# Adaptive-norm transformer layer with fox attention, mLSTM mixers and gated feed-forward

A Trainium2 kernel in Tile, and a series of changes to it. Each change is traced through the code, then its result is given.

The kernel keeps most activations feature-major and splits each operand of `gemm` into a rounded `F32R` part and a remainder, so that `gemm` adds three products per block in PSUM. `ada` turns each conditioning unit into a column group of `mod`, which later scales, shifts and gates the sublayers. The feed-forward network runs over six `GROUPS` of hidden blocks, first for columns 0 to 511 and then for the other 544; `up` computes a block directly, while `sup` uses block sums of `w_gu` that `sums` prepares in the DRAM tensors `dp`. Pools of tagged slots hold all tiles, and the framework derives every semaphore from the order in which the code accesses them.

## The inputs

The reference program's inputs, by name, type and shape:

~~~text
x_prompt: float32 [1, 1024, 1024]
x_sample: float32 [1, 32, 1024]
cache_fox_k: float32 [1, 1, 256, 8, 64]
cache_fox_v: float32 [1, 1, 256, 8, 64]
cache_fox_logf: float32 [1, 1, 256, 8]
state_mlstm_C: float32 [1, 1, 4, 64, 64]
state_mlstm_n: float32 [1, 1, 4, 64]
state_mlstm_m: float32 [1, 1, 4]
c_prompt: float32 [1, 1024]
c_sample: float32 [1, 1024]
w_ada: float32 [1, 1024, 6144]
b_ada: float32 [1, 6144]
w_in: float32 [1, 1024, 3088]
b_mlstm_i: float32 [1, 4]
b_mlstm_f: float32 [1, 4]
mlstm_norm_g: float32 [1, 256]
b_fox_f: float32 [1, 8]
gmlp_ln_g: float32 [1, 256]
gmlp_ln_b: float32 [1, 256]
gmlp_ws: float32 [1, 4, 128, 128]
gmlp_bs: float32 [1, 4, 128]
w_o: float32 [1, 1024, 1024]
ln1_g: float32 [1, 1024]
ln1_b: float32 [1, 1024]
w_gate: float32 [1, 1024, 2816]
w_up: float32 [1, 1024, 2816]
w_down: float32 [1, 2816, 1024]
ln2_g: float32 [1, 1024]
ln2_b: float32 [1, 1024]
~~~

## The kernel

This version passes the check below. Parts that the changes do not touch are left out, as marked.

~~~python
from contextlib import ExitStack
import concourse.bass as bass
import concourse.tile as tile
from concourse import mybir
from concourse.masks import make_identity, make_upper_triangular
F32 = mybir.dt.float32
F32R = mybir.dt.float32r
AF = mybir.ActivationFunctionType
ALU = mybir.AluOpType
AX = mybir.AxisListType
PSUM = bass.MemoryType.PSUM
DRAM = bass.MemoryType.DRAM
P = 128
D = 1024
KT = 8
S = 1024
T = 1056
NS = 32
PAST = 256
GO = (0, 512)
GN = (512, 544)
QD = 2
MM = (((0, 256), (256, 512)), ((0, 272), (272, 544)))
GROUPS = ((0, 3), (3, 3), (6, 4), (10, 4), (14, 4), (18, 4))
WOB = 5
UPF = 0
LWE = 1
NB = (3, 2, 2)
PRE = 4
T1 = (1, 1, 0, 2)
XB, AB = (3, 3)
HPA = 200
HPU = 3000
MLB = (1, 3, 5, 6, 7)
RESE = "pp"
ORDER = "q0 f0 q1 a f1 a q2 f2 k0 k1p s a q3 f3 a v q4 f4 a q5 f5 o a m0 q6 f6 a m1 q7 m2 f7 a m3"
GENG = (0, 1, 1, 0)
FC = (((0, 512),), MM[1])
FP = (0, 1)
MX1 = (2, 1, 1, 1, 3, 2)
RAW = 3
WB = 3
FF = 22
SJ = 3
SJ0 = 4
SE0 = 18
SIL = 1
TS = 1
ALPHA = 2.0 ** 0.25
LN_EPS = 1e-5
HN_EPS = 1e-6
NEG = -1e30
def weave(*parts):
    parts = list(parts)
    while parts:
        for p in list(parts):
            if next(p, parts) is parts:
                parts.remove(p)
def f(ap):
    return ap.bitcast(F32)
class Kernel:
    def __init__(self, ctx, tc, d):
        self.ctx, self.tc, self.nc, self.d = ctx, tc, tc.nc, d
        self.n = 0
        self.adabufs = 2
        self.phase = "start"
    def pool(self, name, bufs=1, ctx=None, **kw):
        if "space" not in kw:
            kw["reuse_waits"] = "tile"
        return (ctx or self.ctx).enter_context(self.tc.tile_pool(name=name, bufs=bufs, **kw))
    def t(self, pool, shape, dt=F32, tag=None, bufs=None):
        self.n += 1
        kw = {} if bufs is None else {"bufs": bufs}
        return pool.tile(shape, dt, tag=tag, name=f"{self.phase}_{tag}_{self.n}", **kw)
    def load(self, out, in_):
        self.lastload = self.nc.sync.dma_start(out, in_)
        return self.lastload
    def store(self, out, in_):
        self.nc.sync.dma_start(out, in_)
    def weights(self, src, nk, ncol, eng=None, loaded=None):
        nc = self.nc
        out = []
        step = min(nk, 1056 // ncol)
        for k0 in range(0, nk, step):
            w = step * ncol
            if loaded:
                raw = loaded[k0 // step]
            else:
                raw = self.t(self.wp, [P, 1056], F32, "raw", RAW)
                self.lastraw = self.load(raw[:, :w], src[:, k0 * ncol:k0 * ncol + w])
            hi = self.t(self.wp, [P, 1056], F32R, "whi", WB)
            lo = self.t(self.wp, [P, 1056], F32R, "wlo", WB)
            nc.scalar.copy(hi[:, :w], raw[:, :w])
            (eng or nc.vector).tensor_tensor(lo[:, :w], raw[:, :w], f(hi[:, :w]), ALU.subtract)
            for k in range(step):
                out.append((hi[:, k * ncol:(k + 1) * ncol], lo[:, k * ncol:(k + 1) * ncol]))
        return out
    def gemm(self, ps, w, cols, xh, xl, start=True, stop=True, more=False):
        nc = self.nc
        n = len(w)
        for k in range(n):
            hi, lo = w[k][0][:, cols], w[k][1][:, cols]
            nc.tensor.matmul(ps, hi, xh(k), start=start and k == 0, stop=False, skip_group_check=more)
            nc.tensor.matmul(ps, hi, xl(k), start=False, stop=False, skip_group_check=more)
            nc.tensor.matmul(ps, lo, xh(k), start=False, stop=stop and k == n - 1, skip_group_check=more)
    def constants(self):
        nc, d = self.nc, self.d
        c = self.cst = self.pool("cst")
        t = lambda shape, tag, dt=F32: self.t(c, shape, dt, tag)
        self.colp = t([P, 92], "colp")
        self.ct = t([P, KT, 2], "ct")
        self.load(self.ct, d["cT"])
        self.ones32 = t([P, 32], "ones32")
        nc.vector.memset(self.ones32, 1.0)
        nc.scalar.preload_act_table_set("natural_log_exp_and_others")
        self.one = self.ones32[:, 0:1]
        four = t([P, 4], "four")
        self.eps5 = four[:, 0:1]
        nc.vector.memset(self.eps5, LN_EPS)
        self.epsa = four[:, 1:2]
        nc.vector.memset(self.epsa, LN_EPS / ALPHA ** 2)
        self.eps6 = four[:, 2:3]
        nc.vector.memset(self.eps6, HN_EPS)
        self.ident = t([P, P], "ident")
        make_identity(nc, self.ident)
        self.tri = t([P, P], "tri")
        make_upper_triangular(nc, self.tri)
        self.maskbig = t([P, P], "maskbig")
        nc.vector.tensor_scalar(self.maskbig, self.tri, NEG, -NEG, ALU.mult, ALU.add)
        self.onesm = t([P, P], "onesm")
        nc.vector.memset(self.onesm, 1.0 / D)
        self.ones8 = t([P, P], "ones8")
        nc.vector.memset(self.ones8, 1.0 / P)
        self.smask = t([P, NS], "smask")
        nc.vector.tensor_tensor(self.smask[0:32], self.tri[0:32, 0:NS], self.ident[0:32, 0:NS], ALU.subtract)
        nc.vector.tensor_scalar(self.smask[0:32], self.smask[0:32], NEG, None, ALU.mult)
        for q in range(1, 4):
            nc.vector.tensor_copy(self.smask[32 * q:32 * q + 32, :], self.smask[0:32, 0:NS])
        self.qsc = four[:, 3:4]
        nc.vector.memset(self.qsc[0:64, :], 0.125)
        nc.vector.memset(self.qsc[64:128, :], 1.0)
        self.cs = t([P, KT, 2], "cs")
        e = t([P, KT, 2], "ce")
        nc.scalar.activation(e, self.ct, AF.Exp, scale=-1.0)
        nc.vector.tensor_scalar(e, e, 1.0, None, ALU.add)
        nc.vector.reciprocal(e, e)
        nc.vector.tensor_tensor(self.cs, self.ct, e, ALU.mult)
        self.mod = t([P, 24, 2, 2], "mod")
        self.sf = t([72, NS], "sf")
    def ada_load(self, u, pool, tag, bufs):
        self.phase = "ada"
        raw = self.t(pool, [P, 2048], F32, tag, bufs)
        self.load(raw, self.d["w_ada"][u])
        return raw
    def ada_pieces(self, u, where):
        self.phase = "ada"
        pool, tags = where
        n = 2048 // len(tags)
        raw = [self.t(pool, [P, n], F32, x, 1) for x in tags]
        for i, x in enumerate(raw):
            self.load(x, self.d["w_ada"][u][:, n * i:n * i + n])
        return raw
    def ada(self, u, pool, tag, bufs, ppool, ptag, loaded=None):
        raw = loaded if loaded is not None else self.ada_load(u, pool, tag, bufs)
        if not isinstance(raw, list):
            raw = [raw]
        n = 8 // len(raw)
        self.phase = "ada"
        nc = self.nc
        ps = self.t(ppool, [P, 512], F32, ptag)
        with self.tc.high_priority(HPU):
            for k in range(KT):
                r = slice(32 * (k % 4), 32 * (k % 4) + 32)
                nc.tensor.matmul(ps[r, :256], self.c32[:, k, :], raw[k // n][:, k % n * 256:k % n * 256 + 256],
                                 start=k < 4, stop=k >= 4)
        a = self.t(self.pada, [P, 272], F32, "tmp", self.adabufs)[:, :256]
        nc.scalar.copy(a, ps[:, :256])
        pt = ps[:, 256:512]
        for half in range(2):
            nc.tensor.transpose(pt[:, half * P:(half + 1) * P], a[:, half * P:(half + 1) * P], self.ident)
        m = self.t(self.pada, [P, 4], F32, "adam", 2)
        nc.vector.tensor_reduce(m.rearrange("p (h j) -> p h j", h=2), pt.rearrange(
            "p (h g j) -> p h j g", h=2, g=4)[:, :, 0:2, :], AX.X, ALU.add)
        self.ada_end(u, m)
    def ada_end(self, u, po):
        for half in range(2):
            self.nc.vector.tensor_scalar(self.mod[:, u, half, :], po[:, 2 * half:2 * half + 2],
                                         self.colp[:, 2 * u + half:2 * u + half + 1],
                                         1.0 if half == 1 or u >= 16 else 0.0, ALU.add, ALU.add)
        if u >= 16:
            self.nc.vector.tensor_scalar(self.mod[:, u], self.mod[:, u], 1.0 / ALPHA, None, ALU.mult)
    def modcol(self, what, k):
        u, half = {"sh1": (k, 0), "sc1": (k, 1), "sh2": (8 + k, 0), "sc2": (8 + k, 1),
                   "g1": (16 + k // 2, k % 2), "g2": (20 + k // 2, k % 2)}[what]
        return [self.mod[:, u, half, j:j + 1] for j in range(2)]
    def parts(self, c, lo, hi):
        if c == 0 or hi <= 512:
            return ((lo, hi, 0),)
        return ((lo, 512, 0), (512, hi, 1)) if lo < 512 else ((lo, hi, 1),)
    def h1_load(self, k):
        x = self.t(self.p0, [P, T], F32, "x", XB)
        self.lastx = self.load(x, self.d["xT"][k])
        return x
    def h1(self, k, x):
        nc = self.nc
        sh, sc = self.modcol("sh1", k), self.modcol("sc1", k)
        h = self.t(self.p0, [P, T], F32, "h", 2)
# ... lines 208 to 216 left out
    def h1parts(self, o, n):
        g = o // 512
        o -= GO[g]
        return [lambda k, x=x: x[:, k, o:o + n] for x in self.h1t[g]]
    def ranges(self, groups):
        return [(GO[g] + a, b - a) for g in groups for a, b in MM[g]]
    def fm_unit(self, src, evac, groups=(0, 1), eng=None):
        self.phase = "fm"
        w = self.weights(src, KT, P, eng)
        for o, n in self.ranges(groups):
            ps = self.t(self.pg, [P, 512], F32, "g")
            self.gemm(ps[:, :n], w, slice(0, P), *self.h1parts(o, n))
            evac(o, n, ps[:, :n])
    def fm_first(self, src):
        self.phase = "fm"
        parts = [(m, o, n) for o, n in ((0, 512), (512, 272), (784, 272)) for m in range(2)]
        banks = [self.t(p, [P, 512], F32, x) for p, x in
                 ((self.pg, "g"), (self.pg, "g"), (self.pg, "g"), (self.pss, "s"), (self.pss, "s"), (self.po, "o"))]
        a, x, raw = {}, {}, []
        def load(k):
            a[k] = self.ada_load(k, self.p0, "araw", AB)
            x[k] = self.h1_load(k)
        def load_w():
            i = len(raw)
            raw.append(self.t(self.wp, [P, 1056], F32, "raw", RAW))
            self.load(raw[i][:, :1024], src[:, 1024 * i:1024 * i + 1024])
        load(0)
        load_w()
        self.load(self.colp, self.d["colp"])
        self.ada(0, self.p0, "araw", AB, self.pt, "t", a[0])
        w = []
        for k in range(KT):
            if k < KT - 1:
                load(k + 1)
                if k == 1:
                    load_w()
                self.ada(k + 1, self.p0, "araw", AB, self.pt, "t", a[k + 1])
            self.h1(k, x[k])
            self.phase = "fm"
# ... lines 256 to 270 left out
    def tm_unit(self, src, ncol, evac, tiles=range(9), eng=None):
# ... lines 272 to 274 left out
        for tt in tiles:
            ps = self.t(self.pg, [P, 512], F32, "g")
            for k in range(KT):
                hi, lo = w[k]
# ... lines 279 to 316 left out
    def evac_raw(self, dst):
        nc = self.nc
        def evac(tt, ps, n):
            if tt < 8:
                raw = self.t(self.sm, [P, 256], F32, "traw", 2)
                nc.scalar.copy(raw, ps[:, :256])
                self.store(dst[:, tt, :], raw)
            else:
                self.store(dst[:n, tt, :], ps[:n, :256])
        return evac
    def rstd(self, out, var, eps, sp, tag, bufs=1):
        nc = self.nc
        nc.scalar.activation(out, var, AF.Ln, bias=eps)
        nc.scalar.activation(out, out, AF.Exp, scale=-0.5)
        v = self.t(sp, list(out.shape), F32, tag, bufs)
        nc.vector.scalar_tensor_tensor(v, var, eps, out, ALU.add, ALU.mult)
        nc.vector.scalar_tensor_tensor(v, v, -0.5, out, ALU.mult, ALU.mult)
        nc.vector.scalar_tensor_tensor(out, v, 1.5, out, ALU.add, ALU.mult)
# ... lines 335 to 349 left out
    def evac_qk(self, h):
        nc = self.nc
        def evac(o, n, ps):
            hi = self.t(self.sm, [P, 272], F32R, "qkh", 3)
            lo = self.t(self.sm, [P, 272], F32R, "qkl", 2)
            kr = self.t(self.sm, [P, 272], F32, "qkr", 3)
            nc.scalar.activation(hi[:, :n], ps, AF.Copy, scale=self.qsc)
            nc.vector.scalar_tensor_tensor(lo[:, :n], ps, self.qsc, f(hi[:, :n]), ALU.mult, ALU.subtract)
            nc.gpsimd.tensor_tensor(kr[:, :n], f(hi[:, :n]), f(lo[:, :n]), ALU.add)
            self.store(self.dqh[h, :, o:o + n], f(hi[:, :n]))
# ... lines 360 to 364 left out
    def evac_mqk(self, i, scale):
        nc = self.nc
        def evac(o, n, ps):
            r = self.t(self.sm, [P, 272], F32, "qkr", 3)
            nc.scalar.activation(r[:, :n], ps, AF.Copy, scale=scale)
            self.store(self.dmqk[:, i, o:o + n], r[:, :n])
        return evac
    def gates(self):
# ... lines 373 to 440 left out
        A = src
        M = tmp[1] if A is tmp[0] else tmp[0]
# ... lines 443 to 495 left out
    def mlstm(self, j):
        self.phase = "mlstm"
        nc, mx = self.nc, self.mx
        L = P if j < 8 else NS
        C = self.C if j < 8 else self.Cs
# ... lines 501 to 604 left out
    def to_mix(self, x, j, L, k0, pool, bank=None):
        nc = self.nc
        ps = bank or self.t(self.pt, [P, 512], F32, "t")
        for i in range(2):
            nc.tensor.transpose(ps[:, i * P:i * P + L], x[:L, i * P:(i + 1) * P], self.ident[:L, :L])
        s = self.t(pool, [P, 2, P], F32, "mixs", 1 if pool is self.mx and self.nextm > 4 else 2)
        nc.scalar.copy(s[:, :, :L], ps[:, :256].rearrange("p (i q) -> p i q", i=2)[:, :, :L])
        c = min(j // 4, 1)
        o = j * P - GO[c]
        self.store(self.dmix[c][:, k0:k0 + 2, o:o + L], s[:, :, :L])
# ... lines 615 to 630 left out
    def fox(self, h, chunks):
# ... lines 632 to 652 left out
        for tiles in chunks:
            o = tiles[0] * P - q0
            n = len(tiles) * P
            yield from self.fox_chunk(h, tiles, nk, n, k1, k2, qp[:, o:o + n], q2[:, o:o + n], v)
    def mixer_pool(self, name, ctx, bufs, **kw):
        self.mx = self.pool(name, ctx=ctx, **kw)
        self.foxbufs = bufs
        self.maskw = self.t(self.mx, [P, 512], F32, "maskw", 1)
        self.nc.gpsimd.memset(self.maskw[:, 0:384], 0.0)
        self.nc.gpsimd.tensor_tensor(self.maskw[:, 384:512], self.tri, self.ident, ALU.subtract)
        self.nc.gpsimd.tensor_scalar(self.maskw[:, 384:512], self.maskw[:, 384:512], NEG, None, ALU.mult)
    def fox_chunk(self, h, tiles, W, nq, k1, k2, qp, q2, v):
# ... lines 665 to 668 left out
        for i in tiles:
# ... lines 670 to 673 left out
            mxs = self.t(mx, [P, 2], F32, "fmx", 3)
            sums = self.t(mx, [P, 2], F32, "fsm", 3)
            pr = t([P, W], F32, "p", b[4])
            banks = []
            for x, (lo, hi) in enumerate(cuts):
# ... lines 679 to 687 left out
                banks.append(s)
            m = mxs[:, len(cuts) - 1:len(cuts)]
            for x, (lo, hi) in enumerate(cuts):
                nc.scalar.activation(pr[:, lo:hi], banks[x][:, :hi - lo], AF.Exp, bias=m,
                                     scale=-1.0 if hi == n else 1.0, accum_out=sums[:, x:x + 1])
            if len(cuts) > 1:
                nc.vector.tensor_tensor(sums[:, 0:1], sums[:, 0:1], sums[:, 1:2], ALU.add)
            nc.vector.reciprocal(sums[:, 0:1], sums[:, 0:1])
            if FP[tiles[0] // 4]:
                nc.scalar.activation(pr[:, :n], pr[:, :n], AF.Copy, scale=sums[:, 0:1])
            else:
                nc.vector.tensor_scalar(pr[:, :n], pr[:, :n], sums[:, 0:1], None, ALU.mult)
            probs.append(pr)
            yield
# ... lines 702 to 708 left out
        for x in range(0, nb, step):
# ... lines 710 to 713 left out
            for b in order[x:x + step]:
                first = max(0, b - tiles[0])
                for y in range(first, len(tiles)):
                    nc.tensor.transpose(ps[:, at + (y - first) * P:at + (y - first + 1) * P],
                                        probs[y][:, b * P:(b + 1) * P], self.ident)
# ... lines 719 to 740 left out
    def fox_sample(self):
# ... lines 742 to 744 left out
        N = PAST + NS
# ... lines 746 to 754 left out
        F = fr[64:72, 0, :]
# ... lines 756 to 772 left out
        for g in range(2):
# ... lines 774 to 796 left out
            nc.scalar.copy(pT[:, 0:2, :].rearrange("p b q -> p (b q)"), ps[:, 0:256])
            nc.scalar.copy(pT[0:NS, 2, :], ps[0:NS, 256:384])
            o = self.t(self.po, [P, 512], F32, "o")
            for x in range(4):
# ... lines 801 to 803 left out
                for b in range(3):
                    w = P if b < 2 else NS
                    vv = vc[:, b, 64 * h:64 * h + 64] if b < 2 else vs[:, 64 * h:64 * h + 64]
                    nc.tensor.matmul(o[r, oc], vv, pT[:w, b, 32 * x:32 * x + 32], start=b == 0, stop=b == 2)
            res = t([P, 2, NS], "fo")
            nc.scalar.copy(res, o[:, :64].rearrange("p (i q) -> p i q", i=2))
            self.store(self.dmix[1][:, 2 + 2 * g:4 + 2 * g, 512:544], res)
    def ln_begin(self, eng, pivot=True, early=False):
        st = {"eng": eng, "pivot": pivot, "sum": False, "order": range(KT)}
        if early:
            st["pv"] = self.t(self.p2, [P, 544], F32, "pv", 1)
        else:
            self.ln_sums(st)
        return st
    def ln_sums(self, st):
        for x in ("zs", "qs") if "pv" in st else ("zs", "qs", "pv"):
            st[x] = self.t(self.pn, [P, 544], F32, x, 1 if x == "pv" else 2)
        st["sum"] = True
    def ln_pivot(self, st, z, sl, pool=None, tag="t"):
        nc = self.nc
        ps = self.t(pool or self.pt, [P, 512], F32, tag)
        n = sl.stop - sl.start
        nc.tensor.matmul(ps[:, :n], self.ones8, z[:, 0, sl], start=True, stop=True)
        nc.scalar.copy(st["pv"][:, sl], ps[:, :n])
        nc.vector.tensor_tensor(z[:, 0, sl], z[:, 0, sl], st["pv"][:, sl], ALU.subtract)
# ... lines 829 to 842 left out
    def ln_stats(self, st, sl):
# ... lines 844 to 847 left out
        for i, x in enumerate([st["zs"][:, sl]] + [x for x, _ in more]):
            nc.tensor.matmul(pm, self.onesm, x, start=i == 0, stop=i == len(more))
        pq = self.t(self.pt, [P, 512], F32, "t")[:, :n]
        for i, x in enumerate([st["qs"][:, sl]] + [x for _, x in more]):
            nc.tensor.matmul(pq, self.onesm, x, start=i == 0, stop=i == len(more))
        r, e, v = st["pv"][:, sl], st["zs"][:, sl], st["qs"][:, sl]
        nc.scalar.activation(v, pm, AF.Square)
# ... lines 855 to 862 left out
    KORDER = (2, 3, 4, 5, 0, 1, 6, 7)
    def operand(self, c, pool):
        if c == 0:
            if c not in self.hh:
                whole = self.whole = [self.t(pool, [P, KT, 512], F32R, x, 1) for x in ("ah", "al")]
                self.hh[c], self.hl[c] = ({**{a: x[:, :, a:b] for a, b in MM[c]}, "all": x} for x in whole)
            return
        new = lambda tag, n: self.t(pool, [P, KT * 272], F32R, tag, 1)[:, :KT * n].rearrange("p (k n) -> p k n", k=KT)
        self.hh[c], self.hl[c] = ({a: new(f"{x}{a}", b - a) for a, b in MM[c]} for x in ("ah", "al"))
    def wo_mix(self, c, ks, cuts=None):
        self.phase = f"wo{c}"
        nc = self.nc
        for a, b in cuts or MM[c]:
            for k in ks:
                r = self.t(self.p2, [P, 272], F32, "tmp", 4)[:, :b - a]
                self.load(r, self.dmix[c][:, k, a:b])
                nc.scalar.copy(self.hh[c][a][:, k], r)
                nc.vector.tensor_tensor(self.hl[c][a][:, k], r, f(self.hh[c][a][:, k]), ALU.subtract)
    def wo_res(self, c, pool):
        z = self.z[c] = self.t(pool, [P, KT, GN[c]], F32, f"z{c}", 1)
        for k in range(KT):
            self.load(z[:, k], self.d["xT"][k, :, GO[c]:GO[c] + GN[c]])
    def wo(self, c, st, cuts, eng, res=None):
# ... lines 886 to 891 left out
        for m in range(KT):
# ... lines 893 to 895 left out
            w = [w[k] for k in ko]
            ps = [self.t(self.pg, [P, 512], F32, "g") for _ in cuts]
            if m == 0:
                for i in range(KT):
# ... lines 900 to 906 left out
    def sublayer_end(self, c, z, m, ps, gate, st, a, b):
        sl = slice(a, b)
        pivot = st and st["pivot"]
        if pivot and m:
            self.nc.gpsimd.tensor_tensor(z[:, m, sl], z[:, m, sl], st["pv"][:, sl], ALU.subtract)
        g = self.modcol(gate, m)
        for x, y, i in self.parts(c, a, b):
            self.lastz = self.nc.vector.scalar_tensor_tensor(z[:, m, x:y], ps[:, x - a:y - a], g[i], z[:, m, x:y],
                                                             ALU.mult, ALU.add)
        if pivot and m == 0:
            self.ln_pivot(st, z, sl)
        if st and st["sum"]:
            self.ln_sum(st, z, m, sl)
    def ln1(self, c, st, a, b):
# ... lines 921 to 937 left out
    def ln1_res(self, c):
        self.phase = f"lna{c}"
        for a, b in MM[c]:
            for k in range(KT):
                zk = self.z[c][:, k, a:b]
                if RESE[c] == "p":
                    self.nc.gpsimd.tensor_scalar(zk, zk, self.colp[:, 48 + k:49 + k], self.colp[:, 56 + k:57 + k],
                                                 ALU.mult, ALU.add)
                else:
                    self.nc.scalar.activation(zk, zk, AF.Identity, bias=self.colp[:, 56 + k:57 + k],
                                              scale=self.colp[:, 48 + k:49 + k])
    def ln_consts(self):
        nc = self.nc
        self.lng = self.t(self.cst, [P, KT, 2], F32, "lng")
        self.lnb = self.t(self.cst, [P, KT, 2], F32, "lnb")
        for i in range(2):
            nc.vector.tensor_tensor(self.lng[:, :, i], self.colp[:, 48:56], self.mod[:, 8:16, 1, i], ALU.mult)
            nc.vector.tensor_tensor(self.lnb[:, :, i], self.colp[:, 56:64], self.mod[:, 8:16, 1, i], ALU.mult)
            nc.vector.tensor_tensor(self.lnb[:, :, i], self.lnb[:, :, i], self.mod[:, 8:16, 0, i], ALU.add)
    def up_weights(self, j):
        return [self.weights(self.d["w_gu"][j][:, i * 1024:(i + 1) * 1024], KT, P) for i in range(2)]
    def up(self, c, j, act, pool, cuts, w=None):
        self.phase = f"up{c}"
        nc, hh, hl = self.nc, self.hh[c], self.hl[c]
        ah, al = act[j] = [self.t(pool, [P, GN[c]], F32R, x, 5) for x in ("acth", "actl")]
        w = w or self.up_weights(j)
        for a, b in cuts:
            ps = []
            for i in range(2):
                p = self.t((self.pg, self.pu)[i], [P, 512], F32, self.utag[i])[:, :b - a]
                key = "all" if b - a == 512 else a
                self.gemm(p, w[i], slice(0, P), lambda k: hh[key][:, k], lambda k: hl[key][:, k])
                ps.append(p)
                if i == 0:
                    yield
                    self.phase = f"up{c}"
            if a == cuts[0][0]:
                sil = self.t(self.p2, [P, 544], F32, "sil", SIL)
            s = sil[:, a:b]
            nc.scalar.activation(s, ps[0], AF.Exp, scale=-1.0)
            nc.scalar.activation(s, s, AF.Ln, bias=self.one)
            nc.scalar.activation(s, s, AF.Exp, scale=-1.0)
            nc.vector.tensor_tensor(s, ps[0], s, ALU.mult)
            nc.vector.tensor_tensor(s, ps[1], s, ALU.mult)
            nc.scalar.copy(ah[:, a:b], s)
            self.lastal = nc.vector.tensor_tensor(al[:, a:b], s, f(ah[:, a:b]), ALU.subtract)
            yield
            self.phase = f"up{c}"
    def sums(self, after=None):
        i, o = self.nsum, self.sumorder
        self.nsum += 1
        blocks = lambda j: self.d["w_gu"][j].rearrange("p (b n) -> p b n", b=4)
        if i < len(o):
            with self.tc.issue_after((after or self.lastload).ins):
                self.store(self.dp[o[i]], blocks(o[i])[:, 2:3].to_broadcast([P, 2, 512]))
        if 0 <= i - 1 < len(o):
            self.nc.gpsimd.dma_start(self.dp[o[i - 1]], blocks(o[i - 1])[:, 0:4:3], accum_op=ALU.add)
    def sup_operand(self):
# ... lines 996 to 1000 left out
        def rows(k):
            x, y = ((self.t(self.px, [P, 544], F32, "c", 2) for _ in range(2)) if k % 2 else
                    (f(self.t(self.px, [P, 544], F32R, z, 1)) for z in ("w2h", "w2l")))
            self.load(x, self.dh[:, k])
            self.load(y, self.dh[:, k + 4])
            return x, y
# ... lines 1007 to 1022 left out
    def corner_store(self):
        for i, x in enumerate(self.whole):
            self.store(self.dx[:, i], f(x[:, 0:4, 256:512]))
    def corner_load(self):
        for i, x in enumerate(self.whole):
            self.load(f(x[:, 0:4, 256:512]), self.dx[:, i])
    def sup_operand0(self):
        nc = self.nc
        tt, stt = nc.vector.tensor_tensor, nc.vector.scalar_tensor_tensor
        self.T0 = ([self.t(self.pT, [P, 4, 512], F32R, x, 1) for x in ("th", "tl")],
                   [self.t(self.pT, [P, 4, 256], F32R, x, 1) for x in ("uh", "ul")])
        a, b = slice(0, 256), slice(256, 512)
        ys = [f(self.t(self.px, [P, 512], F32R, "w2h", 1)), f(self.t(self.px, [P, 512], F32R, "w2l", 1)),
              self.t(self.px, [P, 512], F32, "c", 1), self.t(self.px, [P, 512], F32, "raw2", 1)]
        (th, tl), (uh, ul) = self.T0
        for k in range(4):
            self.phase = "sup"
            x, y = self.t(self.p2, [P, 544], F32, "sil", SIL)[:, :512], ys[k]
            for q, o in ((k, x), (k + 4, y)):
                nc.scalar.activation(o, self.z[0][:, q], AF.Identity, bias=self.modcol("sh2", q)[0],
                                     scale=self.modcol("sc2", q)[0])
            tt(y[:, b], y[:, b], x[:, b], ALU.subtract)
            tt(x[:, b], x[:, a], x[:, b], ALU.subtract)
            stt(x[:, a], x[:, a], -1.0, y[:, b], ALU.mult, ALU.subtract)
            stt(y[:, a], x[:, a], -1.0, y[:, a], ALU.mult, ALU.subtract)
            nc.scalar.copy(th[:, k], x)
            tt(tl[:, k], x, f(th[:, k]), ALU.subtract)
            nc.scalar.copy(uh[:, k], y[:, b])
            tt(ul[:, k], y[:, b], f(uh[:, k]), ALU.subtract)
            yield
        yield
        self.phase = "sup"
        h, l = self.whole
        for k in range(4):
            nc.scalar.copy(h[:, k, b], ys[k][:, a])
            tt(l[:, k, b], ys[k][:, a], f(h[:, k, b]), ALU.subtract)
        yield
    def sup(self, c, j, act, pool):
# ... lines 1061 to 1064 left out
        n = GN[c] // 2
        ah, al = act[j] = [self.t(pool, [P, GN[c]], F32R, x, 5) for x in ("acth", "actl")]
        raw = [self.t(self.wp, [P, 1056], F32, "raw", RAW)[:, :1024] for _ in range(2)]
        raw.append(self.t(self.px, [P, 512], F32, "raw2", 1))
        self.load(raw[0], self.d["w_gu"][j][:, :1024])
        self.load(raw[1], self.dp[j].rearrange("p b n -> p (b n)"))
        self.lastraw = self.load(raw[2], self.d["w_gu"][j][:, 1536:])
        lo, hi = slice(0, 512), slice(512, 1024)
        def split(h, l, x):
            nc.scalar.copy(h, x)
            tt(l, x, f(h), ALU.subtract)
            return [(h[:, k * P:k * P + P], l[:, k * P:k * P + P]) for k in range(x.shape[1] // P)]
# ... lines 1077 to 1082 left out
        w4 = big(raw[1])
        w2 = split(*(self.t(self.px, [P, 512], F32R, x, 1) for x in ("w2h", "w2l")), raw[2])
        a, b = slice(0, n), slice(n, 2 * n)
        own = lambda t, k0: (lambda k: hh[t][:, k0 + k], lambda k: hl[t][:, k0 + k])
# ... lines 1087 to 1092 left out
        def bank():
            self.nbank += 1
            i = self.nbank % 2
            return self.t((self.pg, self.pu)[i], [P, 512], F32, self.utag[i])[:, :n]
        prod = lambda ps, w, x, start=True: self.gemm(ps, w, slice(0, P), *x, start, True, not start)
        small = lambda: self.t(self.p2, [P, 272], F32, "tmp", 4)[:, :n]
        part = lambda: self.t(self.px, [P, 272], F32, "u", 2) if c else small()
        ct = self.t(self.px, [P, 2 * n], F32, "c", 1 + c)
        A = bank()
        prod(A, w1[:4], own(0, 0))
        u1 = small()
        nc.scalar.copy(u1, A)
        B = bank()
# ... lines 1106 to 1113 left out
        C = bank()
# ... lines 1115 to 1146 left out
    def pivot(self, c):
        st = self.ln_begin(self.nc.gpsimd, early=True)
        st["pivot"] = False
        self.phase = f"dn{c}"
        for a, b in MM[c]:
            self.ln_pivot(st, self.z[c], slice(a, b), self.pg, "g")
            for m in range(1, KT):
                z = self.z[c][:, m, a:b]
                st["eng"].tensor_tensor(z, z, st["pv"][:, a:b], ALU.subtract)
        return st
    def down(self, c, g, act, cuts, st=None, kept=None):
        j0, nj = GROUPS[g]
        for m in st["order"] if st else range(KT):
# ... lines 1160 to 1164 left out
            for a, b in cuts:
                p = self.t((self.pg, self.pu)[m % 2], [P, 512], F32, self.utag[m % 2])
                self.gemm(p[:, :b - a], w, slice(m % 2 * P, m % 2 * P + P), lambda k: act[j0 + k][0][:, a:b],
                          lambda k: act[j0 + k][1][:, a:b])
                self.sublayer_end(c, self.z[c], m, p, "g2", st, a, b)
    def ln2_end(self, c, st, a, b):
# ... lines 1171 to 1184 left out
    def ln2(self, c, st, a, b):
# ... lines 1186 to 1188 left out
        for k in range(KT):
# ... lines 1190 to 1195 left out
            nc.scalar.activation(zk, zk, AF.Identity, bias=o, scale=g)
            k0 = k if k >= 6 and c else k - k % 2
            if k % 2 or k0 == k and k >= 6 and c:
                self.store(self.d["o_yT"][k0:k + 1, :, GO[c] + a:GO[c] + b].rearrange("k p n -> p k n"),
                           z[:, k0:k + 1, a:b])
    def mixers(self):
        self.fox_sample()
        for h in range(8):
            parts = [self.fox(h, ((4, 5), (6, 7)))]
            if h in MLB:
                self.nextm += 1
                parts.append(self.mlstm(self.nextm - 1))
            weave(*parts)
    def run(self):
# ... lines 1210 to 1227 left out
        self.dh = t([P, KT, GN[1]], "dh")
        self.dp = {j: t([P, 2, 512], f"dp{j}") for j in range(SJ, FF)}
        self.T = []
        self.nextm = 4
        self.nsum = 0
        self.sumorder = [*range(SJ0, FF), *range(SJ, SJ0)]
        self.dmix = [t([P, KT, GN[c]], f"dmix{c}") for c in range(2)]
        self.pg = self.pool("pg", NB[0], space=PSUM)
        self.pt = self.pool("pt", NB[1], space=PSUM)
        s3 = ExitStack()
# ... lines 1238 to 1272 left out
        def more(n):
            for u in rest[:n]:
                self.ada(u, self.pl, "late", 1, self.pt, "t")
            del rest[:n]
        more(T1[0])
# ... lines 1278 to 1304 left out
        for x in ORDER.split():
            if x[0] in "fm" and HPA:
                with tc.high_priority(HPA):
                    weave(*[iter(emit(y)) for y in x.split("+")])
            else:
                weave(*[iter(emit(y)) for y in x.split("+")])
        after.close()
        s2.close()
        sl.close()
        self.p2 = self.pada = self.pool("p2")
        self.pz = self.pool("pz")
        s8 = ExitStack()
        self.ph = self.pool("ph", ctx=s8)
        self.adabufs = 4
        self.hh, self.hl, self.z = {}, {}, {}
        self.wo_res(0, self.pz)
        self.operand(0, self.ph)
        self.wo_mix(0, self.KORDER[:6], MM[0][:1])
        for i in range(4):
            self.tm_unit(w2[3 + i % 2], 256, (self.evac_gv, self.evac_gmlp)[i % 2], range(4 * (i // 2), 4 + i // 2 * 5),
                         nc.gpsimd if GENG[i] else nc.vector)
        for h in range(QD, PRE):
            self.fm_unit(w3[2 + h], self.evac_qk(h), (1,))
        s6.close()
        self.wo_mix(0, self.KORDER[6:], MM[0][:1])
        self.wo_mix(0, self.KORDER, MM[0][1:])
        s7 = ExitStack()
        self.pn = self.pool("pn", ctx=s7)
        self.ln_consts()
        st = self.ln_begin(nc.gpsimd)
        for cut in MM[0]:
            self.wo(0, st, (cut,), nc.vector)
        self.operand(0, self.ph)
        for a, b in MM[0]:
            weave(self.ln1(0, st, a, b))
        for h in range(PRE, 8):
            self.fm_unit(w3[2 + h], self.evac_qk(h), (1,))
        self.ln1_res(0)
        s1.close()
        s4 = ExitStack()
        self.mixer_pool("mx1", s4, MX1, side="right")
        self.mixers()
        s7.close()
        s5 = ExitStack()
        pa = self.pool("pa0", ctx=s5)
        s9 = ExitStack()
        self.pT = self.pool("pT", ctx=s9)
        self.px = self.pool("px", ctx=s9)
        self.pu, self.utag = self.pg, "gg"
        self.corner_store()
        act, late = {}, {}
        last = len(GROUPS) - 1
        for g, (j0, nj) in enumerate(GROUPS):
            if g == WOB:
                s4.close()
                s3.close()
                self.pu, self.utag = self.pool("pu", 3, space=PSUM), "gu"
                self.pn = self.pool("pn2", side="right")
                pb = self.pb = self.pool("pb", side="right")
                weave(self.up(0, j0 + 1, act, pa, FC[0]))
                while self.nsum <= len(self.sumorder):
                    self.sums(self.lastraw)
                self.operand(1, pb)
                with tc.issue_after(self.lastz.ins):
                    self.wo_mix(1, self.KORDER)
                stb = self.ln_begin(nc.gpsimd)
                self.wo(1, stb, MM[1], nc.vector, pb)
                self.operand(1, pb)
                def norm():
                    for a, b in MM[1]:
                        yield from self.ln1(1, stb, a, b)
                def fill():
                    for j in range(j0 + 2, j0 + nj):
                        yield from self.up(0, j, act, pa, FC[0])
                weave(fill(), norm())
                continue
            for j in range(j0 + (g > 0), j0 + nj + (g < last)):
                if j and self.nsum <= len(self.sumorder):
                    self.sums(self.lastraw)
                if j < SJ0:
                    weave(self.up(0, j, act, pa, FC[0]))
                    if j:
                        for u in range(19 + j, 20 + j + (j == SJ0 - 1)):
                            self.ada(u, None, None, 1, self.pg, "g", late[u])
                    for u in ((20,), (21,), (22, 23), ())[j]:
                        late[u] = self.ada_pieces(u, ((self.pT, ("th",)), (self.pT, ("tl",)), (self.pT, ("uh", "ul")),
                                                      (self.px, ("w2h", "w2l", "c", "raw2")))[u - 20])
                    if j == SJ0 - 1:
                        weave(self.sup_operand0())
                else:
                    weave(self.sup(0, j, act, pa))
            if g == WOB - 1:
                s9.close()
                self.corner_load()
            self.down(0, g, act, FC[0])
            if g == WOB - 2:
                st = self.pivot(0)
        self.ln_sums(st)
        self.down(0, last, act, MM[0], st)
        self.ln1_res(1)
        self.st0 = st
        s5.close()
        s8.close()
        self.ph = self.pool("ph1")
        pa = self.pool("pa1")
        act = {}
        self.px = self.pool("px1")
        operand = self.sup_operand()
        norms = (y for r in MM[0] for y in self.ln2(0, self.st0, *r))
        def norm(n):
            for _ in range(n):
                with tc.issue_after(self.lastal.ins):
                    next(norms, None)
        for g, (j0, nj) in enumerate(GROUPS):
            for j in range(j0 + (g > 0), min(j0 + nj + (g < last), FF - TS)):
                if j >= SJ:
                    weave(self.sup(1, j, act, pa))
                    norm(2)
                    continue
                if j == 2:
                    weave(operand)
                for _ in self.up(1, j, act, pa, MM[1]):
                    if j < 2:
                        next(operand, None)
            if g < last:
                self.down(1, g, act, MM[1])
            if g == last - 2:
                st = self.pivot(1)
        st.update(order=(4, 5, 6, 7, 0, 1, 2, 3))
        self.ln_sums(st)
        n = nj * 256
        t = self.t(self.pz, [P, 4, n], F32R, "z0", 1)
        w = self.last_weights(((t[:, 0], t[:, 1]), (t[:, 2], t[:, 3])), (2, 3))
        act2 = dict(act)
        lw = [self.up_weights(j) for j in range(FF - TS, FF)]
        for half, (a, b) in enumerate(MM[1][::-1]):
            for j, lwj in zip(range(FF - TS, FF), lw):
                weave(self.up(1, j, (act, act2)[half], pa, ((a, b),), lwj))
            if half == 0:
                h, l = (self.t(pb, [P, KT * 272], F32R, f"{x}{a}", 1) for x in ("ah", "al"))
                w.update(self.last_weights(((h[:, :n], l[:, :n]), (h[:, n:2 * n], l[:, n:2 * n])), (0, 1)))
            if half:
                st.update(direct=st["order"][-2:], more=[])
            self.down(1, last, (act, act2)[half], ((a, b),), st, w)
            if half:
                self.ln2_end(1, st, a, b)
            else:
                weave(self.ln2(1, st, a, b))
def build(tc, d):
    with ExitStack() as ctx:
        Kernel(ctx, tc, d).run()
_OUTS = {
# ... lines 1457 to 1460 left out
def _layout(inputs):
    import numpy as np
    g = {k: np.asarray(v) for k, v in inputs.items()}
    a = {}
    def units(w, ncol):
        K, N = w.shape
        return w.reshape(K // 128, 128, N // ncol, ncol).transpose(2, 1, 0, 3).reshape(N // ncol, 128, -1)
# ... lines 1468 to 1505 left out
def _collect(r):
    import numpy as np
    y = r["o_yT"].reshape(1024, 1056).T
    k = r["o_kT"].transpose(2, 0, 1)
    v = r["o_v"].reshape(1, 1, 1024, 8, 64)
    def state(C, n, m):
        return (C.transpose(1, 0, 2).reshape(1, 1, 4, 64, 64), n.T.reshape(1, 1, 4, 64), m.reshape(1, 1, 4))
    out = (y[None, :1024], y[None, 1024:], k[None, None, :1024], v, r["o_lf"].reshape(1, 1, 1024, 8),
           *state(r["o_C"], r["o_n"], r["o_m"]),
           k[None, None, 1024:], r["o_vs"].reshape(1, 1, 32, 8, 64), r["o_lfs"].reshape(1, 1, 32, 8),
           *state(r["o_Cs"], r["o_ns"], r["o_ms"]), r["o_vn"].reshape(1, 1, 32, 256))
    return tuple(np.ascontiguousarray(z) for z in out)
def program(arrays):
    import concourse.bacc as bacc
    nc = bacc.Bacc("TRN2", target_bir_lowering=False, num_devices=1)
    d = {k: nc.dram_tensor(k, v.shape, mybir.dt.from_np(v.dtype), kind="ExternalInput").ap()
         for k, v in arrays.items()}
    for k, s in _OUTS.items():
        d[k] = nc.dram_tensor(k, s, F32, kind="ExternalOutput").ap()
    with tile.TileContext(nc, schedule_with_timeline_sim=True) as tc:
        build(tc, d)
    return nc
def kernel(**inputs):
    from concourse.bass_utils import run_bass_kernel_spmd
    arrays = _layout(inputs)
    nc = program(arrays)
    r = run_bass_kernel_spmd(nc, [arrays], core_ids=[0])
    return _collect(r.results[0])
~~~

## The check

Each version is built for the chip and then run in the instruction-level simulator with its race detector on. The run must end, and the outputs must be finite and agree with the reference within bounds. A version can fail by a data race (a PSUM bank conflict among them), a semaphore race, a deadlock, NaN or inf, wrong values, a read of memory that it has not written, or a refusal by the build. The simulator fills memory that was never written with NaN and refuses most reads of bytes that still belong to an earlier tile. Tile gives a tile its slot at its first write; tiles of one tag take their slots in the order in which the code first writes them, while other ready work may be reordered; a deadlock over slots is found when the kernel is built.

## Change 1, to the kernel above

~~~diff
--- before.py
+++ after.py
@@ -159,7 +159,7 @@
         raw = [self.t(pool, [P, n], F32, x, 1) for x in tags]
         for i, x in enumerate(raw):
             self.load(x, self.d["w_ada"][u][:, n * i:n * i + n])
-        return raw
+        self.ada(u, None, None, 1, self.pg, "g", raw)
     def ada(self, u, pool, tag, bufs, ppool, ptag, loaded=None):
         raw = loaded if loaded is not None else self.ada_load(u, pool, tag, bufs)
         if not isinstance(raw, list):
@@ -1352,7 +1352,7 @@
         self.px = self.pool("px", ctx=s9)
         self.pu, self.utag = self.pg, "gg"
         self.corner_store()
-        act, late = {}, {}
+        act = {}
         last = len(GROUPS) - 1
         for g, (j0, nj) in enumerate(GROUPS):
             if g == WOB:
@@ -1383,12 +1383,8 @@
                     self.sums(self.lastraw)
                 if j < SJ0:
                     weave(self.up(0, j, act, pa, FC[0]))
-                    if j:
-                        for u in range(19 + j, 20 + j + (j == SJ0 - 1)):
-                            self.ada(u, None, None, 1, self.pg, "g", late[u])
-                    for u in ((20,), (21,), (22, 23), ())[j]:
-                        late[u] = self.ada_pieces(u, ((self.pT, ("th",)), (self.pT, ("tl",)), (self.pT, ("uh", "ul")),
-                                                      (self.px, ("w2h", "w2l", "c", "raw2")))[u - 20])
+                    self.ada_pieces(20 + j, ((self.pT, ("th",)), (self.pT, ("tl",)), (self.pT, ("uh", "ul")),
+                                             (self.px, ("w2h", "w2l", "c", "raw2")))[j])
                     if j == SJ0 - 1:
                         weave(self.sup_operand0())
                 else:
~~~

The change makes `ada_pieces` call `ada` right after its loads, once for each `j` below `SJ0`, and drops the `late` dictionary that deferred those calls. Two things are to be checked: whether `mod` units 20 to 23 are all written before `down(0, 0, ...)` reads them as `g2`, and whether the single-buffer `th`, `tl`, `uh`, `ul`, `w2h`, `w2l`, `c` and `raw2` slots are released before `sup_operand0` rewrites them.

`GROUPS[0]` is `(0, 3)`, so with `g == 0` the loop runs `j` over 0, 1, 2 and 3, all below `SJ0 = 4`. Each turn loads unit `20 + j` and calls `self.ada(u, None, None, 1, self.pg, "g", raw)`; the `None` pool is unused because `loaded` is given. With 1, 1, 2 and 4 pieces, `n` is 8, 8, 4 and 2, so `raw[k // n]` covers all eight `k` inside pieces of 2048, 2048, 1024 and 512 columns. `ada_end` writes `self.mod[:, u]` for 20 to 23. `self.down(0, g, act, FC[0])` follows the loop, and its `"g2"` gate reads unit `20 + k // 2`, so every read has its write before it.

The pieces are read by the matmuls of their own `ada`: eight each on `th` and `tl`, four each on `uh` and `ul`, two each on the four `px` tiles. All precede `weave(self.sup_operand0())`, whose first writes therefore wait for them. Those matmuls need one of three `g` banks, freed by `up` and by the preceding `tensor_reduce`, both of which come before `sup_operand0` in the code; the one `sil` slot that `up` and `sup_operand0` share goes to the tiles of `up` first. No circle forms, and the sizes agree: 4 × 512, 4 × 256 and 512 floats.

Verdict: it passes the check.

Result: the version passed the check.

## Change 2, on top of change 1

~~~diff
--- before.py
+++ after.py
@@ -1362,8 +1362,6 @@
                 self.pn = self.pool("pn2", side="right")
                 pb = self.pb = self.pool("pb", side="right")
                 weave(self.up(0, j0 + 1, act, pa, FC[0]))
-                while self.nsum <= len(self.sumorder):
-                    self.sums(self.lastraw)
                 self.operand(1, pb)
                 with tc.issue_after(self.lastz.ins):
                     self.wo_mix(1, self.KORDER)
~~~

The change removes the loop at `g == WOB` that kept calling `sums` until `nsum` passed the length of `sumorder`. Two things are to be checked: whether `dp[SJ]` has received both its store and its accumulation before `sup(1, SJ, ...)` reads it, and whether every other `dp` entry is either complete from the calls in the `j` loop or read by no `sup`.

`sumorder` is `[*range(SJ0, FF), *range(SJ, SJ0)]`: indices 0 to 17 hold 4 to 21, and index 18 holds 3. A call of `sums` stores `dp[o[i]]` for `i = nsum` and accumulates into `dp[o[i - 1]]`, so `dp[3]` is stored at 18 and accumulated at 19. The `j` loop calls `sums` for `j` = 1 to 18, since groups 0 to 4 end at 3, 6, 10, 14 and 18 and `g == WOB` ends in `continue`. From `self.nsum = 0` these eighteen calls use 0 to 17; calls 18 and 19 belonged to the removed loop.

In the second pass group 0 reaches `j = 3`, and `sup(1, 3, ...)` issues `self.load(raw[1], self.dp[j].rearrange("p b n -> p (b n)"))`. All of `dp[3]` is unwritten, hence NaN in the simulator.

Entries 4 to 20 are stored at 0 to 16 and accumulated at 1 to 17, before any `sup` needs them. `dp[21]` loses its accumulation, but `FF - TS` stops `sup` at 20 and `up` loads block 21 from `w_gu`. The unwritten `dp[3]` alone breaks the run.

Verdict: it produces NaN or inf.

Result: the version produced NaN or inf.

~~~text
NonfiniteError: start_dp3_16_72 has 131072 nan elements, 100%
~~~

## Change 3, to the kernel above

~~~diff
--- before.py
+++ after.py
@@ -1362,8 +1362,6 @@
                 self.pn = self.pool("pn2", side="right")
                 pb = self.pb = self.pool("pb", side="right")
                 weave(self.up(0, j0 + 1, act, pa, FC[0]))
-                while self.nsum <= len(self.sumorder):
-                    self.sums(self.lastraw)
                 self.operand(1, pb)
                 with tc.issue_after(self.lastz.ins):
                     self.wo_mix(1, self.KORDER)
@@ -1379,19 +1377,13 @@
                 weave(fill(), norm())
                 continue
             for j in range(j0 + (g > 0), j0 + nj + (g < last)):
-                if j and self.nsum <= len(self.sumorder):
+                if j and self.nsum <= FF:
                     self.sums(self.lastraw)
                 if j < SJ0:
                     weave(self.up(0, j, act, pa, FC[0]))
-                    if j:
-                        for u in range(19 + j, 20 + j + (j == SJ0 - 1)):
-                            self.ada(u, None, None, 1, self.pg, "g", late[u])
-                    for u in ((20,), (21,), (22, 23), ())[j]:
-                        late[u] = self.ada_pieces(u, ((self.pT, ("th",)), (self.pT, ("tl",)), (self.pT, ("uh", "ul")),
-                                                      (self.px, ("w2h", "w2l", "c", "raw2")))[u - 20])
-                    if j == SJ0 - 1:
+                else:
+                    if j == SJ0:
                         weave(self.sup_operand0())
-                else:
                     weave(self.sup(0, j, act, pa))
             if g == WOB - 1:
                 s9.close()
~~~

The change drops the final `sums` loop and the `ada` calls for units 20 to 23, loosens the `sums` guard to `FF`, and moves `sup_operand0` from `j == SJ0 - 1` to `j == SJ0`. Two things are to be checked: whether `sup_operand0` reads `z[0]` before `down(0, 0, ...)` adds to it, and whether `mod` units 20 to 23 are written before `down` reads them as `g2`.

Group 0 runs `j` = 0 to 3, all below `SJ0 = 4`, and then reaches `self.down(0, g, act, FC[0])`. The value `j == SJ0` first occurs in group 1. `sublayer_end` has by then added group 0's gated product to every block of `z[0]`, and `sup_operand0` takes `self.z[0][:, q]` as the input of its scale and shift. The operand thus contains part of the feed-forward output, which is a fault of wrong values.

Units 20 to 23 were filled by the deleted `self.ada(u, None, None, 1, self.pg, "g", late[u])`, which ran for 20 at `j = 1`, 21 at `j = 2`, and 22 and 23 at `j = 3`. In `down(0, 0, ...)` block `m = 0` calls `self.modcol(gate, m)` with `"g2"`, which selects `self.mod[:, 20, 0, 0:1]`. The `scalar_tensor_tensor` into `z[:, m, x:y]` takes that column as its scalar, so it reads a part of `mod` that was never written.

This read is met first: `sup_operand0` must wait for that instruction's write to `z[0]` before it can show the other fault.

Verdict: it reads memory that it has not written, or goes out of bounds.

Result: the version read memory that it had not written, or went out of bounds.

~~~text
RuntimeError: Attempt to read data for sbuf tensor start_mod_49_151 (id: 18) accessed memory that's uninitialized
~~~
